# A change to a kernel

A Trainium2 kernel in Tile. Each change is traced through the code before it is run; then its result is given, and at the end why.

## The inputs

From the reference program:

~~~python
D_MODEL = 1024
BATCH = 1
SEQ = 1024
DEPTH = 1
GRID_W = 64
HEAD_DIM = 64
N_HEADS_DIL = 8
N_HEADS_NA = 8
WIDTH_DIL = N_HEADS_DIL * HEAD_DIM
WIDTH_NA = N_HEADS_NA * HEAD_DIM
DIL_PATTERNS = ((128, 1), (512, 4), (2048, 16))
QUERY_BLOCK = 64
NA_ROWS_MAX = 8
NA_COLS = 16
T5_BUCKETS = 32
T5_MAX_DISTANCE = 1024
D_FF = 2816
CONV_WIDTH = 3
RMS_EPS = 1e-6
IN_SPLITS = (WIDTH_DIL, WIDTH_DIL, WIDTH_DIL, WIDTH_NA, WIDTH_NA, WIDTH_NA, D_MODEL, D_MODEL)
IN_COLS = sum(IN_SPLITS)
kernel_name = "hybrid_dilated_neighbourhood_gated_encoder"
_drawn_inputs = setup_inputs
def setup_inputs(seed: int = 0) -> dict:
    key = jax.random.key(seed)
    ks = jax.random.split(key, 20)
    f32 = jnp.float32
    nrm = lambda k, shape, s: (jax.random.normal(k, shape, f32) * s)
    return {
        "x": nrm(ks[0], (BATCH, SEQ, D_MODEL), 1.0),
        "c": nrm(ks[1], (BATCH, D_MODEL), 1.0),
        "w_ada": nrm(ks[2], (DEPTH, D_MODEL, 6 * D_MODEL), D_MODEL ** -0.5),
        "b_ada": nrm(ks[3], (DEPTH, 6 * D_MODEL), 0.02),
        "g_mix": 1.0 + nrm(ks[4], (DEPTH, D_MODEL), 0.02),
        "w_in": nrm(ks[5], (DEPTH, D_MODEL, IN_COLS), D_MODEL ** -0.5),
        "rel_bias": nrm(ks[6], (T5_BUCKETS, N_HEADS_DIL), 0.5),
        "na_rpb": nrm(ks[7], (DEPTH, N_HEADS_NA, 2 * NA_ROWS_MAX - 1, 2 * NA_COLS - 1), 0.5),
        "w_branch_dil": nrm(ks[8], (DEPTH, WIDTH_DIL, D_MODEL), WIDTH_DIL ** -0.5),
        "w_branch_na": nrm(ks[9], (DEPTH, WIDTH_NA, D_MODEL), WIDTH_NA ** -0.5),
        "w_out": nrm(ks[10], (DEPTH, D_MODEL, D_MODEL), D_MODEL ** -0.5),
        "g_ffn": 1.0 + nrm(ks[11], (DEPTH, D_MODEL), 0.02),
        "w_up": nrm(ks[12], (DEPTH, D_MODEL, 2 * D_FF), D_MODEL ** -0.5),
        "conv_w": nrm(ks[13], (DEPTH, CONV_WIDTH, 2 * D_FF), CONV_WIDTH ** -0.5),
        "conv_b": nrm(ks[14], (DEPTH, 2 * D_FF), 0.01),
        "w_down": nrm(ks[15], (DEPTH, D_FF, D_MODEL), D_FF ** -0.5),
        "g_final": 1.0 + nrm(ks[16], (D_MODEL,), 0.02),
    }
def setup_inputs(seed=0):
    import zlib
    import numpy as np
    out = dict(_drawn_inputs(seed))
    spreads = {}
    factors = {'g_mix': 8.0, 'g_ffn': 4.053, 'conv_b': 21.502, 'g_final': 8.289}
    for name, (base, spread) in spreads.items():
        noise = np.random.default_rng([zlib.crc32(name.encode()), seed]).standard_normal(out[name].shape)
        drawn = base * np.exp(spread * noise) if base else spread * noise
        out[name] = __import__('jax').numpy.asarray(drawn.astype(out[name].dtype))
    for name, factor in factors.items():
        out[name] = (out[name] * factor).astype(out[name].dtype)
    return out
~~~

## The kernel

This version passes the check below. Parts that the changes do not touch are left out, as marked.

~~~python
import math
import numpy as np
import concourse.bass as bass
from concourse import mybir
FT = mybir.dt.float32
FR = mybir.dt.float32r
AF = mybir.ActivationFunctionType
OP = mybir.AluOpType
PSUM = bass.MemoryType.PSUM
DRAM = bass.MemoryType.DRAM
S = 1024
D = 1024
KT = 8
FF = 22
EPS = 1e-6
NEG = -1e30
BIG = 3.0e38
NA_T0 = (0, 2, 6, 10)
NA_NC = (6, 8, 8, 6)
NA_W = 2688
def hybrid_encoder(tc, xT, c, w_ada, small, w_in, p1_bias, p23_bias, na_bias, ln2_mult, ident, w_br, w_out,
                   w_up, w_down, out):
    nc = tc.nc
    act, dve, pool, pe, sp = nc.scalar, nc.vector, nc.gpsimd, nc.tensor, nc.sync
    const = tc.alloc_tile_pool(name="const", bufs=1)
    wpool = tc.alloc_tile_pool(name="w", bufs=2)
    dram = tc.alloc_tile_pool(name="scr", bufs=1, space=DRAM)
    def f(ap):
        return ap.bitcast(FT)
    idt = const.tile([128, 128], FT, name="idt")
    sp.dma_start(idt, ident)
    sm = const.tile([128, 248], FT, name="sm")
    cs = const.tile([128, KT], FT, name="cs")
    sp.dma_start(cs, c)
    ones = const.tile([128, 1], FT, name="ones")
    dve.memset(ones, 1.0)
    ada = const.tile([128, 48], FT, name="ada")
    am1 = const.tile([128, KT], FT, name="am1")
    am2 = const.tile([128, KT], FT, name="am2")
    b_ada, g_mix, g_ffn, g_fin = sm[:, 0:48], sm[:, 48:56], sm[:, 56:64], sm[:, 64:72]
    conv = sm[:, 72:248].rearrange("p (j m) -> p j m", j=4)
    def split(raw, hi, lo, lo_eng):
        act.activation(hi, raw, AF.Copy)
        lo_eng.tensor_tensor(lo, raw, f(hi), OP.subtract)
    def weights(src, lo_eng, n=KT):
        raw = wpool.tile([128, KT, 128], FT, name="wraw")
        sp.dma_start(raw[:, :n], src)
        hi = wpool.tile([128, KT, 128], FR, name="whi")
        lo = wpool.tile([128, KT, 128], FR, name="wlo")
        split(raw[:, :n], hi[:, :n], lo[:, :n], lo_eng)
        return hi, lo
    def product(psum, w, m, cols, ks, first=True, last=True):
        whi, wlo = w
        mhi, mlo = m
        n = len(ks)
        for i, (kw, km) in enumerate(ks):
            pe.matmul(psum, whi[:, kw], mhi[:, km, cols], start=first and i == 0, stop=False)
            pe.matmul(psum, whi[:, kw], mlo[:, km, cols], start=False, stop=False)
            pe.matmul(psum, wlo[:, kw], mhi[:, km, cols], start=False, stop=last and i == n - 1)
    own = [(k, k) for k in range(KT)]
    halves = [slice(0, 512), slice(512, 1024)]
    hpool = tc.alloc_tile_pool(name="h", bufs=1, side="right")
    h = [hpool.tile([128, KT, S], FR, name=n) for n in ("hhi", "hlo")]
    ps_g = tc.alloc_tile_pool(name="psg", bufs=2, space=PSUM)
    qkpool = tc.alloc_tile_pool(name="qk", bufs=3)
    def sq_sums(pcol, parts, t0, n):
        for t in range(n):
            for i, sq in enumerate(parts):
                pe.matmul(pcol[:, t:t + 1], sq[:, (t0 + t) * 128:(t0 + t + 1) * 128], ones, start=i == 0,
                          stop=i == len(parts) - 1)
    def rstd_of(pcol, work, n):
        r = work.tile([128, KT], FT, name="rs", bufs=2)
        dve.tensor_scalar(r[:, :n], pcol[:, :n], 1.0 / D, EPS, OP.mult, OP.add)
        act.activation(r[:, :n], r[:, :n], AF.Sqrt)
        dve.reciprocal(r[:, :n], r[:, :n])
        return r
    def bcast(r, psum_pool, tag, n=4):
        pb = psum_pool.tile([128, 512], FT, name="pbc", tag=tag)
        for t in range(n):
            pe.transpose(pb[:, t * 128:(t + 1) * 128], r[:, t:t + 1].to_broadcast([128, 128]), idt)
        return pb
    def modulate(xn, hi, lo, a, b, work, lo_eng):
        act.activation(hi, xn, AF.Identity, bias=b, scale=a)
        t = work.tile([128, xn.shape[-1]], FT, name="mt", bufs=4)
        dve.tensor_scalar(t, xn, a, b, OP.mult, OP.add)
        lo_eng.tensor_tensor(lo, t, f(hi), OP.subtract)
    def ada_chunk(j, work, psum_pool, n_dve):
        wt = [work.tile([128, 4, 512], FT, name="wada", bufs=4) for _ in range(2)]
        for q in range(4):
            sp.dma_start(wt[q // 2][:, 2 * (q % 2):2 * (q % 2) + 2], w_ada[j][:, 2 * q:2 * q + 2])
        acc = work.tile([128, 512], FT, name="adacc", bufs=2)
# ... lines 92 to 99 left out
        pa = psum_pool.tile([128, 4], FT, name="pada", tag="pc", bufs=1)
# ... lines 101 to 104 left out
    with tc.tile_pool(name="start", bufs=2) as work, tc.tile_pool(name="psst", bufs=1, space=PSUM) as ps_s:
        sig = work.tile([128, KT], FT, name="sig", bufs=1)
        act.activation(sig, cs, AF.Sigmoid)
        dve.tensor_tensor(cs, cs, sig, OP.mult)
        x = work.tile([128, KT, S], FT, name="x", bufs=1)
        sqt = work.tile([128, 4, 512], FT, name="sqt", tag="wada", bufs=4).rearrange("p a b -> p (a b)")
        sums = [sqt[:, :S], sqt[:, S:]]
        for k in range(KT):
            sp.dma_start(x[:, k], xT[k])
            for cols in halves:
                acc = sums[k // 4][:, cols]
                if k % 4 == 0:
                    act.activation(acc, x[:, k, cols], AF.Square)
                else:
                    sq = work.tile([128, 512], FT, name="mt", bufs=4)
                    act.activation(sq, x[:, k, cols], AF.Square)
                    (pool if k < 4 else dve).tensor_tensor(acc, acc, sq, OP.add)
        pcol = ps_s.tile([128, KT], FT, name="pcol")
        sq_sums(pcol, sums, 0, KT)
        sp.dma_start(sm, small)
        r = rstd_of(pcol, work, KT)
        for hf in range(2):
            pb = bcast(r[:, 4 * hf:], ps_s, "pbc")
            bc = work.tile([128, 512], FT, name="mt", bufs=4)
            act.activation(bc, pb, AF.Copy)
            for k in range(KT):
                (pool if k % 3 == 2 else dve).tensor_tensor(x[:, k, halves[hf]], x[:, k, halves[hf]], bc, OP.mult)
        for j in (2, 0, 3, 1):
            ada_chunk(j, work, ps_s, 6)
            if j < 2:
                ks = slice(4 * j, 4 * j + 4)
                dve.scalar_tensor_tensor(am1[:, ks], ada[:, 8 + 4 * j:12 + 4 * j], 1.0, g_mix[:, ks], OP.add, OP.mult)
                for hf in range(2):
                    for k in range(4 * j, 4 * j + 4):
                        modulate(x[:, k, halves[hf]], h[0][:, k, halves[hf]], h[1][:, k, halves[hf]],
                                 am1[:, k:k + 1], ada[:, k:k + 1], work, pool if k % 2 == 1 else dve)
    def qk_tiles(br, pr):
        qt, kt = ((0, 4), (12, 16))[br]
        qs = [qkpool.tile([128, S], FR, name="qs") for _ in range(2)]
        ks = [qkpool.tile([128, S], FR, name="ks") for _ in range(2)]
        kl = qkpool.tile([128, S], FR, name="kl", bufs=2)
        w = weights(w_in[qt + pr], pool)
        for cols in halves:
            p = ps_g.tile([128, 512], FT, name="pj")
# ... lines 149 to 161 left out
        if br == 0:
            for i in range(2):
                q = qkpool.tile([128, S], FR, name="qb", bufs=2)
# ... lines 165 to 170 left out
        for cols in halves:
            p = ps_g.tile([128, 512], FT, name="pj")
# ... lines 173 to 179 left out
    va_s = dram.tile([S, 512], FT, name="vas")
    va_b = dram.tile([9, 128, 512], FT, name="vab")
    vb_c = dram.tile([S, 512], FT, name="vbc")
    vb_s = [dram.tile([64 * n, 512], FT, name=f"vb{cb}") for cb, n in enumerate(NA_NC)]
    g_scr = dram.tile([16, 128, S], FT, name="gs")
    o_scr = [dram.tile([4, 128, S], FT, name=n) for n in ("oa", "ob")]
    def va_load(head, work):
        cc = slice(64 * head, 64 * head + 64)
        vr = work.tile([128, 17, 64], FT, name="vr", bufs=1)
        sp.dma_start(vr[:, 0:8], va_s.rearrange("(t p) n -> p t n", p=128)[:, :, cc])
        sp.dma_start(vr[:, 8:15], va_b[1:8].rearrange("j p n -> p j n")[:, :, cc])
        for x_, j in ((15, 0), (16, 8)):
            sp.dma_start(vr[0:64, x_], va_b[j, 0:64, cc])
        return vr
    def va_chunks(cc):
        v4 = va_s.rearrange("(r t) n -> r t n", r=4)[:, :, cc]
        for r in range(4):
            sp.dma_start(va_b[1:8, 32 * r:32 * r + 32, cc], v4[r, 16:240].rearrange("(j p) n -> j p n", p=32))
        for j, t0 in ((0, 0), (8, 240)):
            sp.dma_start(va_b[j, 0:64, cc].rearrange("(r p) n -> r p n", r=4), v4[:, t0:t0 + 16])
    def vb_load(head, work):
        cc = slice(64 * head, 64 * head + 64)
        vr = work.tile([128, 17, 64], FT, name="vr", bufs=1)
        for cb in range(4):
            n = NA_NC[cb]
            sp.dma_start(vr[:16 * n, 4 * cb:4 * cb + 4], vb_s[cb].rearrange("(g p) n -> p g n", g=4)[:, :, cc])
        return vr
    def vb_chunks(cc):
        for cb in range(4):
            t0, n = NA_T0[cb], NA_NC[cb]
            for r in range(4):
                sp.dma_start(vb_s[cb].rearrange("(w r t) n -> r w t n", r=4, t=n)[r, :, :, cc],
                             vb_c[256 * r:256 * r + 256, cc].rearrange("(w t) n -> w t n", t=16)[:, t0:t0 + n])
    with tc.tile_pool(name="vph", bufs=2, reuse_waits="tile") as work, tc.tile_pool(name="psv", bufs=1, space=PSUM, reuse_waits="tile") as ps_s:
        qk = qk_tiles(0, 0)
        for br, t0 in ((0, 8), (1, 20)):
            for hv in range(2):
                hi = work.tile([128, KT, 256], FR, name="vwh")
                lo = work.tile([128, KT, 256], FR, name="vwl")
                for t in range(2):
                    raw = wpool.tile([128, KT, 128], FT, name="wraw")
                    sp.dma_start(raw, w_in[t0 + 2 * hv + t])
                    split(raw, hi[:, :, t * 128:(t + 1) * 128], lo[:, :, t * 128:(t + 1) * 128], pool)
                for st in range(8):
                    p = ps_s.tile([128, 256], FT, name="pv", bufs=4)
# ... lines 225 to 229 left out
                    vs = work.tile([128, 256], FT, name="vs", bufs=4)
# ... lines 231 to 236 left out
    ps_a = tc.alloc_tile_pool(name="psa", bufs=2, space=PSUM, reuse_waits="tile")
    def finish_o(po, dst):
        act.activation(dst, po[64:128], AF.Copy)
        dve.tensor_tensor(dst, po[0:64], dst, OP.add)
    def block_chunks(b):
        lo, hi = 32 * b - 16, 32 * b + 16
        if b == 0:
            return ((16, 48), (0, 16)), 192, 192
        if b == 7:
            return ((240, 256), (208, 240)), 0, 192
        return ((lo, hi), (hi, hi + 32)), 64, 256
    def attend_dil(pr, qk, work):
        qs, ks, kl, qb = qk
        u = [work.tile([128, S], FT, name=n) for n in ("u1", "u23")]
        st = work.tile([128, 2, 4, 8], FT, name="st")
        for i in range(2):
# ... lines 253 to 256 left out
            bt = work.tile([128, 768], FT, name="bias", bufs=2)
# ... lines 258 to 261 left out
            vv = work.tile([128, 17, 128], FR, name="vv")
            for m, cs_ in ((128, slice(0, 15)), (64, slice(15, 17))):
                act.activation(vv[:m, cs_, 0:64], vr[:m, cs_], AF.Copy)
                pool.tensor_tensor(vv[:m, cs_, 64:128], vr[:m, cs_], f(vv[:m, cs_, 0:64]), OP.subtract)
            def softmax(d, bias, pp, mi, li):
                dve.tensor_tensor_reduce(pp, d, bias, -1.0, BIG, OP.add, OP.min, mi)
                act.activation(pp, pp, AF.Exp, bias=mi, scale=-1.0, accum_out=li)
            def split_t(pt, m=128, c0=0, c1=512, tt=None):
                th, tl = tt or (work.tile([128, 512], FR, name="th", bufs=3), work.tile([128, 512], FR, name="tl", bufs=3))
                act.activation(th[:m, c0:c1], pt[:m, c0:c1], AF.Copy)
                dve.tensor_tensor(tl[:m, c0:c1], pt[:m, c0:c1], f(th[:m, c0:c1]), OP.subtract)
                return th, tl
            for r in range(4):
                s = ps_a.tile([128, 512], FT, name="S")
                P = work.tile([128, 2, 256], FT, name="P", bufs=5)
# ... lines 277 to 284 left out
                pt = ps_a.tile([128, 512], FT, name="T")
# ... lines 286 to 290 left out
                if r % 2 == 0:
                    po = ps_a.tile([128, 512], FT, name="O")
# ... lines 293 to 301 left out
            for n, bs in enumerate(((0, 7), (1, 2), (3, 4), (5, 6))):
                s = ps_a.tile([128, 512], FT, name="S")
                P = work.tile([128, 2, 256], FT, name="P", bufs=5)
# ... lines 305 to 319 left out
                for js in ([grp] if n < 3 else [(4, 5), (6, 7)]):
                    pt = ps_a.tile([128, 512], FT, name="T")
# ... lines 322 to 335 left out
                    for j in js:
# ... lines 337 to 339 left out
                        for part in parts:
                            z = part[0] // 4
                            fresh = po[z] is None
                            if fresh:
                                po[z] = ps_a.tile([128, 512], FT, name="O")
# ... lines 345 to 353 left out
        xs = work.tile([128, 2, 2, 8], FT, name="xs")
# ... lines 355 to 357 left out
        fa = work.tile([128, 2, 2, 8], FT, name="fa")
        fb = work.tile([128, 2, 2, 8], FT, name="fb")
        fl = work.tile([128, 2, 8], FT, name="fl")
# ... lines 361 to 370 left out
        fx = work.tile([128, 2, 8], FT, name="fx")
# ... lines 372 to 374 left out
        for g, fac in ((0, fa[:, 0]), (1, fx)):
            for z in range(2):
                fw = work.tile([128, 4, 2, 64], FT, name="P", bufs=5)
                act.activation(fw, fac[:, :, 4 * z:4 * z + 4].rearrange("p i b -> p b i")
                               .rearrange("p b (i o) -> p b i o", o=1).to_broadcast([128, 4, 2, 64]), AF.Copy)
                pt = ps_a.tile([128, 512], FT, name="T")
# ... lines 381 to 389 left out
    def attend_na(pr, qk, work):
        qs, ks, kl, qb = qk
        oT = work.tile([128, S], FT, name="u1")
        for i in range(2):
# ... lines 394 to 396 left out
            st = work.tile([128, 2, 8], FT, name="stb")
            vr = vb_load(head, work)
            vv = work.tile([128, 17, 128], FR, name="vv")
# ... lines 400 to 404 left out
            for cb in range(4):
                t0, n = NA_T0[cb], NA_NC[cb]
                kn = 48 * n
                bt = work.tile([128, 768], FT, name="bias", bufs=2)
                sp.dma_start(bt[:, :2 * kn], na_bias[head][:, col:col + 2 * kn])
                P = work.tile([128, 2, 384], FT, name="P", bufs=5)
                for R in range(2):
                    s = ps_a.tile([128, 512], FT, name="S")
# ... lines 413 to 428 left out
            for pair in ((0, 3), (1, 2)):
# ... lines 430 to 433 left out
                for sp4 in spots:
                    pt = ps_a.tile([128, 512], FT, name="T")
                    for x_, (cb, g, R) in enumerate(sp4):
                        pe.transpose(pt[:m, 128 * x_:128 * x_ + 128], pn[cb][:, R, m * (g - R):m * (g - R) + m], idt)
                    th = work.tile([128, 512], FR, name="th", bufs=3)
                    tl = work.tile([128, 512], FR, name="tl", bufs=3)
# ... lines 440 to 442 left out
                po = ps_a.tile([128, 512], FT, name="O")
# ... lines 444 to 457 left out
    def gate_tile(t, work):
        w = weights(w_in[24 + t], pool)
        for cols in halves:
            p = ps_g.tile([128, 512], FT, name="pj")
            product(p, w, h, cols, own)
            g = work.tile([128, 512], FT, name="gs")
            act.activation(g, p, AF.Copy)
            sp.dma_start(g_scr[t][:, cols], g)
    with tc.tile_pool(name="at", bufs=2, reuse_waits="tile") as work:
        lnm = work.tile([128, 384], FT, name="lnm", bufs=1)
        sp.dma_start(lnm, ln2_mult)
        for n in range(8):
            (attend_dil, attend_na)[n // 4](n % 4, qk, work)
# ... lines 471 to 473 left out
            gate_tile(2 * n + 1, work)
    ps_a.release()
    qkpool.release()
    ps_g.release()
    hpool.release()
    ps = tc.alloc_tile_pool(name="ps", bufs=1, space=PSUM, reuse_waits="tile")
    mxpool = tc.alloc_tile_pool(name="mx", bufs=1, side="right", reuse_waits="tile")
    x2 = mxpool.tile([128, KT, S], FT, name="x2")
    mpool = tc.alloc_tile_pool(name="mg", bufs=1, side="right", reuse_waits="tile")
    ms = [mpool.tile([128, KT, S], FR, name=n) for n in ("mhi", "mlo")]
    with tc.tile_pool(name="gate", bufs=1, reuse_waits="tile") as work:
        o = [None, None]
        for br in range(2):
            if br == 0:
                raw = work.tile([128, 512], FT, name="oraw", bufs=6)
            o[br] = [work.tile([128, 4, S], FR, name=f"o{br}{n}") for n in ("hi", "lo")]
            for hf in range(2):
                for pr in range(4):
                    if br + hf + pr:
                        raw = work.tile([128, 512], FT, name="oraw", bufs=6)
                    sp.dma_start(raw, o_scr[br][pr][:, halves[hf]])
                    split(raw, o[br][0][:, pr, halves[hf]], o[br][1][:, pr, halves[hf]], dve)
        for m in range(KT):
            w = weights(w_br[m], pool)
            for hf in range(2):
                sg = []
                for br in range(2):
                    g = work.tile([128, 512], FT, name="g", bufs=4)
                    sp.dma_start(g, g_scr[8 * br + m][:, halves[hf]])
                    act.activation(g, g, AF.Sigmoid)
                    p = ps.tile([128, 512], FT, name="pj", bufs=6)
                    product(p, w, o[br], halves[hf], [(4 * br + k, k) for k in range(4)])
                    dve.tensor_tensor(g, p, g, OP.mult)
                    sg.append(g)
                dve.tensor_tensor(sg[0], sg[0], sg[1], OP.add)
                split(sg[0], ms[0][:, m, halves[hf]], ms[1][:, m, halves[hf]], dve)
    h2pool = tc.alloc_tile_pool(name="h2", bufs=1, reuse_waits="tile")
    h2 = [h2pool.tile([128, KT, S], FR, name=n) for n in ("h2hi", "h2lo")]
    with tc.tile_pool(name="mix", bufs=4, reuse_waits="tile") as work:
        for hf in range(2):
            cols = halves[hf]
            sqa = work.tile([128, 512], FT, name="sqa", bufs=2)
            for m in range(KT):
                w = weights(w_out[m], pool)
                xr = work.tile([128, 512], FT, name="mt")
                sp.dma_start(xr, xT[m][:, cols])
                p = ps.tile([128, 512], FT, name="pj", bufs=6)
                product(p, w, ms, cols, own)
                xx = x2[:, m, cols]
                dve.scalar_tensor_tensor(xx, p, ada[:, 16 + m:17 + m], xr, OP.mult, OP.add)
                sq = sqa if m == 0 else work.tile([128, 512], FT, name="mt")
                act.activation(sq, xx, AF.Square)
                if 0 < m < KT - 1:
                    pool.tensor_tensor(sqa, sqa, sq, OP.add)
            pcol = ps.tile([128, KT], FT, name="pcol")
            sq_sums(pcol, (sqa, sq), 0, 4)
            bc = bcast(rstd_of(pcol, work, 4), ps, "pbc")
            for k in range(KT):
                xn = work.tile([128, 512], FT, name="mt")
                dve.tensor_tensor(xn, x2[:, k, cols], bc, OP.mult)
                modulate(xn, h2[0][:, k, cols], h2[1][:, k, cols], am2[:, k:k + 1],
                         ada[:, 24 + k:25 + k], work, pool if k % 3 == 2 else dve)
    mpool.release()
    with tc.tile_pool(name="ffn", bufs=2, reuse_waits="tile") as work:
        def up(t):
            w = weights(w_up[t], pool)
            y = work.tile([128, S], FT, name="cv", bufs=3)
            ph = []
            for hf in range(2):
                p = ps.tile([128, 512], FT, name="pj", bufs=6)
                product(p, w, h2, halves[hf], own)
                act.activation(y[:, halves[hf]], p, AF.Identity, bias=conv[:, 3, t:t + 1], scale=conv[:, 1, t:t + 1])
                ph.append(p)
            w0, w2 = conv[:, 0, t:t + 1], conv[:, 2, t:t + 1]
            def tap(dst, src, wt):
                dve.scalar_tensor_tensor(y[:, dst], src, wt, y[:, dst], OP.mult, OP.add)
            tap(slice(256, 768), ph[0], w0)
            tap(slice(768, 1024), ph[1][:, 0:256], w0)
            tap(slice(1, 256), ph[1][:, 256:511], w0)
            tap(slice(0, 256), ph[0][:, 256:512], w2)
            tap(slice(256, 768), ph[1], w2)
            tap(slice(768, 1023), ph[0][:, 1:256], w2)
            return y
        groups = [range(0, 6), range(6, 12), range(12, 17), range(17, 22)]
        def down(gi, acts, hfs):
            fs = groups[gi]
            n = len(fs)
            for m in range(KT):
                w = weights(w_down[m][:, fs[0]:fs[-1] + 1], pool, n)
                for hf in hfs:
                    p = ps.tile([128, 512], FT, name="pj", bufs=6)
                    for i in range(n):
                        ahi, alo = acts[i]
                        pe.matmul(p, w[0][:, i], ahi[:, halves[hf]], start=i == 0, stop=False)
                        pe.matmul(p, w[0][:, i], alo[:, halves[hf]], start=False, stop=False)
                        pe.matmul(p, w[1][:, i], ahi[:, halves[hf]], start=False, stop=i == n - 1)
                    xx = x2[:, m, halves[hf]]
                    dve.scalar_tensor_tensor(xx, p, ada[:, 40 + m:41 + m], xx, OP.mult, OP.add)
                    if len(hfs) == 1:
                        sq = work.tile([128, 512], FT, name="sq" if m else "sqa")
                        if m == 0:
                            sqa = sq
                        act.activation(sq, xx, AF.Square)
                        if 0 < m < KT - 1:
                            pool.tensor_tensor(sqa, sqa, sq, OP.add)
            if len(hfs) == 1:
                pcol = ps.tile([128, KT], FT, name="pcol")
                sq_sums(pcol, (sqa, sq), 0, 4)
                bc = bcast(rstd_of(pcol, work, 4), ps, "pbc")
                for m in range(KT):
                    xx = x2[:, m, halves[hfs[0]]]
                    dve.scalar_tensor_tensor(xx, xx, g_fin[:, m:m + 1], bc, OP.mult, OP.mult)
                    sp.dma_start(out[m][:, halves[hfs[0]]], xx)
        for gi, fs in enumerate(groups):
            acts = []
            for ft in fs:
                yv = up(ft)
                yg = up(FF + ft)
                act.activation(yg, yg, AF.Gelu_apprx_tanh)
                dve.tensor_tensor(yv, yv, yg, OP.mult)
                ahi = work.tile([128, S], FR, name="ahi", bufs=8)
                alo = work.tile([128, S], FR, name="alo", bufs=8)
                split(yv, ahi, alo, dve)
                acts.append((ahi, alo))
            if gi < len(groups) - 1:
                down(gi, acts, (0, 1))
            else:
                down(gi, acts, (0,))
                down(gi, acts, (1,))
    h2pool.release()
    for p in (mxpool, ps, dram, wpool, const):
        p.release()
_POS = np.array([4 * t + r for r in range(4) for t in range(256)])
def _bucket(rel):
    n, exact = 16, 8
    a = np.abs(rel)
    af = np.maximum(a, 1).astype(np.float32)
    large = exact + (np.log(af / np.float32(exact)) / np.float32(math.log(1024 / exact))
                     * np.float32(n - exact)).astype(np.int32)
    large = np.minimum(large, n - 1)
    return np.where(rel > 0, n, 0) + np.where(a < exact, a, large)
def _p1_index():
    p = np.arange(128)[:, None]
    def window(u0, u1):
        r, u = np.divmod(np.arange(4 * (u1 - u0)), u1 - u0)
        rel = 4 * (u0 + u - 16 - p % 32) + r - p // 32
        return np.where(np.abs(rel) <= 64, _bucket(rel), 32)
    return np.concatenate([window(32, 48), window(0, 32), window(32, 64), window(16, 32)], axis=1)
def _p23_index():
    p, u = np.arange(128)[:, None], np.arange(384)[None, :]
    dt = u - 128 - p
    near, far = np.abs(dt) <= 64, dt % 4 == 0
    return np.where(near | far, _bucket(4 * dt), 32), np.where(near & far, math.log(2.0), 0.0).astype(np.float32)
# ... lines 627 to 640 left out
def _rows(w):
    k, n = w.shape[0] // 128, w.shape[1] // 128
    return w.reshape(k, 128, n, 128).transpose(2, 1, 0, 3)
def _cols(v):
    return v.reshape(-1, 128).T
def _layout(x, c, w_ada, b_ada, g_mix, w_in, rel_bias, na_rpb, w_branch_dil, w_branch_na, w_out, g_ffn, w_up, conv_w,
            conv_b, w_down, g_final):
    neg = np.full((8, 1), NEG, np.float32)
# ... lines 649 to 668 left out
def kernel(**inputs):
# ... lines 670 to 675 left out
    args = {k: nc.dram_tensor(k, v.shape, mybir.dt.from_np(v.dtype), kind="ExternalInput").ap()
            for k, v in arrays.items()}
    out = nc.dram_tensor("out", (KT, 128, S), FT, kind="ExternalOutput").ap()
# ... lines 679 to 686 left out
~~~

## The check

Each version is built for the chip and then run in the instruction-level simulator with its race detector on. The run must end, and the outputs must be finite and agree with the reference within bounds. A version can fail by a data race, a semaphore race, a deadlock, NaN or inf, wrong values, a read of memory that it has not written, or a refusal by the build. The simulator fills memory that was never written with NaN and refuses most reads of bytes that still belong to an earlier tile. Tile gives a tile its slot at its first write; tiles of one tag take their slots in the order in which the code first writes them, while other ready work may be reordered; a deadlock over slots is found when the kernel is built.

## Change 1, to the kernel above

~~~diff
--- before.py
+++ after.py
@@ -1,3 +1,4 @@
+import contextlib
 import math
 import numpy as np
 import concourse.bass as bass
@@ -68,8 +69,12 @@
             for i, sq in enumerate(parts):
                 pe.matmul(pcol[:, t:t + 1], sq[:, (t0 + t) * 128:(t0 + t + 1) * 128], ones, start=i == 0,
                           stop=i == len(parts) - 1)
-    def rstd_of(pcol, work, n):
-        r = work.tile([128, KT], FT, name="rs", bufs=2)
+    def add_sums(pcol, sq, first):
+        for t in range(4):
+            pe.matmul(pcol[:, t:t + 1], sq[:, t * 128:(t + 1) * 128], ones, start=first, stop=not first,
+                      skip_group_check=True)
+    def rstd_of(pcol, n):
+        r = wpool.tile([128, KT], FT, name="rs", bufs=2)
         dve.tensor_scalar(r[:, :n], pcol[:, :n], 1.0 / D, EPS, OP.mult, OP.add)
         act.activation(r[:, :n], r[:, :n], AF.Sqrt)
         dve.reciprocal(r[:, :n], r[:, :n])
@@ -122,7 +127,7 @@
         pcol = ps_s.tile([128, KT], FT, name="pcol")
         sq_sums(pcol, sums, 0, KT)
         sp.dma_start(sm, small)
-        r = rstd_of(pcol, work, KT)
+        r = rstd_of(pcol, KT)
         for hf in range(2):
             pb = bcast(r[:, 4 * hf:], ps_s, "pbc")
             bc = work.tile([128, 512], FT, name="mt", bufs=4)
@@ -479,6 +484,9 @@
     ps = tc.alloc_tile_pool(name="ps", bufs=1, space=PSUM, reuse_waits="tile")
     mxpool = tc.alloc_tile_pool(name="mx", bufs=1, side="right", reuse_waits="tile")
     x2 = mxpool.tile([128, KT, S], FT, name="x2")
+    for cols in halves:
+        for m in range(KT):
+            sp.dma_start(x2[:, m, cols], xT[m][:, cols])
     mpool = tc.alloc_tile_pool(name="mg", bufs=1, side="right", reuse_waits="tile")
     ms = [mpool.tile([128, KT, S], FR, name=n) for n in ("mhi", "mlo")]
     with tc.tile_pool(name="gate", bufs=1, reuse_waits="tile") as work:
@@ -507,43 +515,203 @@
                     sg.append(g)
                 dve.tensor_tensor(sg[0], sg[0], sg[1], OP.add)
                 split(sg[0], ms[0][:, m, halves[hf]], ms[1][:, m, halves[hf]], dve)
-    h2pool = tc.alloc_tile_pool(name="h2", bufs=1, reuse_waits="tile")
-    h2 = [h2pool.tile([128, KT, S], FR, name=n) for n in ("h2hi", "h2lo")]
-    with tc.tile_pool(name="mix", bufs=4, reuse_waits="tile") as work:
-        for hf in range(2):
-            cols = halves[hf]
-            sqa = work.tile([128, 512], FT, name="sqa", bufs=2)
-            for m in range(KT):
-                w = weights(w_out[m], pool)
-                xr = work.tile([128, 512], FT, name="mt")
-                sp.dma_start(xr, xT[m][:, cols])
-                p = ps.tile([128, 512], FT, name="pj", bufs=6)
-                product(p, w, ms, cols, own)
-                xx = x2[:, m, cols]
-                dve.scalar_tensor_tensor(xx, p, ada[:, 16 + m:17 + m], xr, OP.mult, OP.add)
-                sq = sqa if m == 0 else work.tile([128, 512], FT, name="mt")
-                act.activation(sq, xx, AF.Square)
-                if 0 < m < KT - 1:
-                    pool.tensor_tensor(sqa, sqa, sq, OP.add)
-            pcol = ps.tile([128, KT], FT, name="pcol")
-            sq_sums(pcol, (sqa, sq), 0, 4)
-            bc = bcast(rstd_of(pcol, work, 4), ps, "pbc")
-            for k in range(KT):
-                xn = work.tile([128, 512], FT, name="mt")
-                dve.tensor_tensor(xn, x2[:, k, cols], bc, OP.mult)
-                modulate(xn, h2[0][:, k, cols], h2[1][:, k, cols], am2[:, k:k + 1],
-                         ada[:, 24 + k:25 + k], work, pool if k % 3 == 2 else dve)
+    def operand(t, hi, lo, lo_eng):
+        act.activation(hi, t, AF.Copy)
+        lo_eng.tensor_tensor(lo, t, f(hi), OP.subtract)
+    STEPS = (("11", "B11"), ("S2", "T2"), ("S1", "T1"), ("S3", "T3"), ("12", "B21"), ("S4", "B22"), ("22", "T4"))
+    names = tuple(b for _, b in STEPS)
+    def a_operands(raw, n, work, st):
+        a11, a12, a21, a22 = raw[0][:, 0], raw[0][:, 1], raw[1][:, 0], raw[1][:, 1]
+        ws = big([128, 2, n, 128])
+        S2, S1 = ws[:, 0], ws[:, 1]
+        def pair(src, names, hi, lo):
+            split(src, hi, lo, pool)
+            for i, name in enumerate(names):
+                st[name] = (hi[:, i], lo[:, i])
+        pool.tensor_tensor(S1, a21, a22, OP.add)
+        pool.tensor_tensor(S2, S1, a11, OP.subtract)
+        pool.tensor_tensor(a21, a11, a21, OP.subtract)
+        hi, lo = (wpool.tile([128, KT, 128], FR, name=t).rearrange("p (a b) m -> p a b m", a=2)[:, :, :n]
+                  for t in ("whi", "wlo"))
+        pair(raw[0], ("11", "12"), hi, lo)
+        yield
+        hi, lo = (work.tile([128, 2, n, 128], FR, name=t, bufs=3) for t in ("wsh", "wsl"))
+        pair(ws, ("S2", "S1"), hi, lo)
+        dve.tensor_tensor(a12, a12, S2, OP.subtract)
+        yield
+        hi, lo = (work.tile([128, 2, n, 128], FR, name=t, bufs=3) for t in ("wsh", "wsl"))
+        pair(raw[1], ("S3", "22"), hi, lo)
+        yield
+        s4 = big([128, 2, n, 128], FR)
+        pair(raw[0][:, 1:2], ("S4",), s4[:, 0:1], s4[:, 1:2])
+        yield
+    def products(st, n, moving, done, seq=range(7)):
+        p, c = {}, {}
+        def bank(x_):
+            p[x_] = ps.tile([128, 512], FT, name="pj", bufs=6)
+            return p[x_]
+        def tmp(x_):
+            c[x_] = keep.tile([128, 512], FT, name="wc", bufs=3)
+            return c[x_]
+        for j in seq:
+            a, b = STEPS[j]
+            x_ = "abcdacd"[j]
+            psum = bank(x_) if j < 4 else p[x_]
+            whi, wlo = st[a]
+            for k in range(n):
+                bhi, blo = moving(b, k)
+                pe.matmul(psum, whi[:, k], bhi, start=j < 4 and k == 0, stop=False, skip_group_check=True)
+                pe.matmul(psum, whi[:, k], blo, start=False, stop=False, skip_group_check=True)
+                pe.matmul(psum, wlo[:, k], bhi, start=False, stop=k == n - 1, skip_group_check=True)
+                if k == 1:
+                    yield -1
+            if j == 0:
+                act.activation(tmp("t"), psum, AF.Copy)
+            elif j == 1:
+                dve.tensor_tensor(c["t"], psum, c["t"], OP.add)
+            elif j == 2:
+                dve.tensor_tensor(tmp("v"), psum, c["t"], OP.add)
+            elif j == 3:
+                dve.tensor_tensor(c["v"], psum, c["v"], OP.add)
+                done(1, 1, c["v"])
+            elif j == 4:
+                done(0, 0, psum)
+            elif j == 5:
+                dve.tensor_tensor(psum, psum, c["t"], OP.add)
+                done(0, 1, psum)
+            else:
+                dve.tensor_tensor(c["t"], psum, c["t"], OP.add)
+                done(1, 0, c["t"])
+            yield j
+    def reserve(tile_pool, tags):
+        for name, size, bufs in tags:
+            tile_pool.tile([128, size // 4], FT, name=name, bufs=bufs)
+    keep = tc.alloc_tile_pool(name="keep", bufs=1, reuse_waits="tile")
+    reserve(keep, (("wc", 2048, 3), ("big", 4096, 9)))
+    def big(shape, dtype=FT):
+        return keep.tile(shape, dtype, name="big", bufs=9)
+    G = 3
+    movs = {g0: {} for g0 in range(0, 9, G)}
+    rest = (9, 10, 20, 21)
+    def moved(n, src):
+        hi, lo = ((work2 if n in ("B11", "T2", "T1") or n + e == "T3h" else work1).tile(
+            [128, 512], FR, name=n + e, bufs=G) for e in "hl")
+        operand(src, hi, lo, dve)
+        return hi, lo
+    def a_load(i):
+        ra = big([128, S])
+        sp.dma_start(ra, a_scr[i])
+        return ra
+    def b_operands(g0, mov):
+        ra = [[a_load(i + 11 * j) for j in range(2)] for i in range(g0, g0 + G)]
+        b = [(r[0][:, :512], r[0][:, 512:], r[1][:, :512], r[1][:, 512:]) for r in ra]
+        mov["B11"] = [moved("B11", b[k][0]) for k in range(G)]
+        yield
+        t2 = []
+        mov["T2"] = []
+        for k in range(G):
+            b11, b12, b21, b22 = b[k]
+            t = work2.tile([128, 512], FT, name="tt", bufs=G)
+            t2.append(t)
+            dve.tensor_tensor(b11, b12, b11, OP.subtract)
+            dve.tensor_tensor(t, b22, b11, OP.subtract)
+            mov["T2"].append(moved("T2", t))
+            dve.tensor_tensor(b12, b22, b12, OP.subtract)
+        yield
+        mov["T1"] = [moved("T1", b[k][0]) for k in range(G)]
+        yield
+        mov["T3"] = [moved("T3", b[k][1]) for k in range(G)]
+        yield
+        mov["B21"] = [moved("B21", b[k][2]) for k in range(G)]
+        for k in range(G):
+            dve.tensor_tensor(b[k][2], b[k][2], t2[k], OP.subtract)
+        yield
+        mov["B22"] = [moved("B22", b[k][3]) for k in range(G)]
+        yield
+        mov["T4"] = [moved("T4", b[k][2]) for k in range(G)]
+        yield
+    def end_operands(ends):
+        ra = [a_load(i) for i in rest]
+        spots = [(hf, i) for hf in range(2) for i in range(4)]
+        for j in range(7):
+            for x_, (hf, i) in enumerate(spots):
+                if x_ // G == j:
+                    ends[hf, i] = moved(names[j], ra[i][:, halves[hf]])
+            yield
+    def acc(m, hf, src):
+        xx = x3[:, m, halves[hf]]
+        dve.scalar_tensor_tensor(xx, src, ada[:, 40 + m:41 + m], xx, OP.mult, OP.add)
+    jobs = [(g0, q) for g0 in range(0, 9, G) for q in range(4)]
+    def down_load(g0, q):
+        raw = []
+        for i in range(2):
+            r = wpool.tile([128, KT, 128], FT, name="wraw").rearrange("p (a b) m -> p a b m", a=2)[:, :, :G]
+            sp.dma_start(r, w_down[q + 4 * i].rearrange("p (a b) m -> p a b m", a=2)[:, :, g0:g0 + G])
+            raw.append(r)
+        return raw
+    oppool = tc.alloc_tile_pool(name="ops", bufs=1, reuse_waits="tile")
+    ops = {n: [oppool.tile([128, 4, 512], FR, name=n + e) for e in ("hi", "lo")] for n in ("B21", "B11")}
+    early = tc.alloc_tile_pool(name="early", bufs=1, reuse_waits="tile")
+    x_scr = dram.tile([128, KT, S], FT, name="xs")
+    a_scr = dram.tile([FF, 128, S], FT, name="as")
+    shift2 = ada[:, 24:32]
+    dshift = am1[:, :4]
+    dve.tensor_tensor(dshift, shift2[:, 4:], shift2[:, :4], OP.subtract)
+    def shifted(src, b, hi, lo):
+        act.activation(hi, src, AF.Identity, bias=b)
+        dve.scalar_tensor_tensor(lo, src, b, f(hi), OP.add, OP.subtract)
+    def out_tile(hf, m, sqa, scaled):
+        cols = halves[hf]
+        w = weights(w_out[m], dve)
+        p = ps.tile([128, 512], FT, name="pj", bufs=6)
+        product(p, w, ms, cols, own)
+        xx = x2[:, m, cols]
+        dve.scalar_tensor_tensor(xx, p, ada[:, 16 + m:17 + m], xx, OP.mult, OP.add)
+        sp.dma_start(x_scr[:, m, cols], xx)
+        sq = sqa if m == 0 else keep.tile([128, 512], FT, name="wc", bufs=3)
+        act.activation(sq, xx, AF.Square)
+        act.activation(scaled, xx, AF.Copy, scale=am2[:, m:m + 1])
+        if 0 < m < KT - 1:
+            pool.tensor_tensor(sqa, sqa, sq, OP.add)
+        return sq
+    def up_load(t):
+        raw = []
+        for i in range(2):
+            r = big([128, KT, 128]) if t % 2 else wpool.tile([128, KT, 128], FT, name="wraw")
+            sp.dma_start(r, w_up[t + FF * i])
+            raw.append(r.rearrange("p (a b) m -> p a b m", a=2))
+        return raw
+    raw = [big([128, 2, 512]) for _ in range(4)]
+    m1 = [raw[k // 2][:, k % 2] for k in range(KT)]
+    m2 = [x2[:, k, :512] for k in range(KT)]
+    sq2 = early.tile([128, 2, 512], FT, name="sq2")
+    for m in range(KT):
+        sq = out_tile(0, m, sq2[:, 0], m1[m])
+    pcol = ps.tile([128, KT], FT, name="pcol")
+    add_sums(pcol, sq2[:, 0], True)
+    add_sums(pcol, sq, False)
+    bc = bcast(rstd_of(pcol, 4), ps, "pbc")
+    for k in range(KT):
+        dve.tensor_tensor(m1[k], m1[k], bc, OP.mult)
+        hi, lo = ops[("B11", "B21")[k // 4]]
+        shifted(m1[k], shift2[:, k:k + 1], hi[:, k % 4], lo[:, k % 4])
+    for m in range(KT - 1):
+        out_tile(1, m, sq2[:, 1], m2[m])
+    sts = [{} for _ in range(FF)]
+    late_mm = contextlib.ExitStack()
+    late_mm.enter_context(tc.manual_schedule(engines={pe.engine}))
+    sq = out_tile(1, KT - 1, sq2[:, 1], m2[KT - 1])
     mpool.release()
-    with tc.tile_pool(name="ffn", bufs=2, reuse_waits="tile") as work:
-        def up(t):
-            w = weights(w_up[t], pool)
-            y = work.tile([128, S], FT, name="cv", bufs=3)
-            ph = []
-            for hf in range(2):
-                p = ps.tile([128, 512], FT, name="pj", bufs=6)
-                product(p, w, h2, halves[hf], own)
-                act.activation(y[:, halves[hf]], p, AF.Identity, bias=conv[:, 3, t:t + 1], scale=conv[:, 1, t:t + 1])
-                ph.append(p)
+    oppool2 = tc.alloc_tile_pool(name="ops2", bufs=1, side="right", reuse_waits="tile")
+    for n in ("T2", "T1", "T3"):
+        ops[n] = [oppool2.tile([128, 4, 512], FR, name=n + e) for e in ("hi", "lo")]
+    late = x2.bitcast(FR)
+    ops["B22"] = [late[:, 4 * i:4 * i + 4, 512:] for i in range(2)]
+    ops["T4"] = [late[:, 4 * i:4 * i + 4, :512] for i in range(2)]
+    with tc.tile_pool(name="up", bufs=2, reuse_waits="tile") as work:
+        def conv_in(y, t, hf, src):
+            act.activation(y[:, halves[hf]], src, AF.Identity, bias=conv[:, 3, t:t + 1], scale=conv[:, 1, t:t + 1])
+        def conv_taps(y, t, ph):
             w0, w2 = conv[:, 0, t:t + 1], conv[:, 2, t:t + 1]
             def tap(dst, src, wt):
                 dve.scalar_tensor_tensor(y[:, dst], src, wt, y[:, dst], OP.mult, OP.add)
@@ -553,55 +721,149 @@
             tap(slice(0, 256), ph[0][:, 256:512], w2)
             tap(slice(256, 768), ph[1], w2)
             tap(slice(768, 1023), ph[0][:, 1:256], w2)
-            return y
-        groups = [range(0, 6), range(6, 12), range(12, 17), range(17, 22)]
-        def down(gi, acts, hfs):
-            fs = groups[gi]
-            n = len(fs)
-            for m in range(KT):
-                w = weights(w_down[m][:, fs[0]:fs[-1] + 1], pool, n)
-                for hf in hfs:
-                    p = ps.tile([128, 512], FT, name="pj", bufs=6)
-                    for i in range(n):
-                        ahi, alo = acts[i]
-                        pe.matmul(p, w[0][:, i], ahi[:, halves[hf]], start=i == 0, stop=False)
-                        pe.matmul(p, w[0][:, i], alo[:, halves[hf]], start=False, stop=False)
-                        pe.matmul(p, w[1][:, i], ahi[:, halves[hf]], start=False, stop=i == n - 1)
-                    xx = x2[:, m, halves[hf]]
-                    dve.scalar_tensor_tensor(xx, p, ada[:, 40 + m:41 + m], xx, OP.mult, OP.add)
-                    if len(hfs) == 1:
-                        sq = work.tile([128, 512], FT, name="sq" if m else "sqa")
-                        if m == 0:
-                            sqa = sq
-                        act.activation(sq, xx, AF.Square)
-                        if 0 < m < KT - 1:
-                            pool.tensor_tensor(sqa, sqa, sq, OP.add)
-            if len(hfs) == 1:
-                pcol = ps.tile([128, KT], FT, name="pcol")
-                sq_sums(pcol, (sqa, sq), 0, 4)
-                bc = bcast(rstd_of(pcol, work, 4), ps, "pbc")
-                for m in range(KT):
-                    xx = x2[:, m, halves[hfs[0]]]
-                    dve.scalar_tensor_tensor(xx, xx, g_fin[:, m:m + 1], bc, OP.mult, OP.mult)
-                    sp.dma_start(out[m][:, halves[hfs[0]]], xx)
-        for gi, fs in enumerate(groups):
-            acts = []
-            for ft in fs:
-                yv = up(ft)
-                yg = up(FF + ft)
-                act.activation(yg, yg, AF.Gelu_apprx_tanh)
-                dve.tensor_tensor(yv, yv, yg, OP.mult)
-                ahi = work.tile([128, S], FR, name="ahi", bufs=8)
-                alo = work.tile([128, S], FR, name="alo", bufs=8)
-                split(yv, ahi, alo, dve)
-                acts.append((ahi, alo))
-            if gi < len(groups) - 1:
-                down(gi, acts, (0, 1))
-            else:
-                down(gi, acts, (0,))
-                down(gi, acts, (1,))
-    h2pool.release()
-    for p in (mxpool, ps, dram, wpool, const):
+        def up_products(t, st, seq=range(7)):
+            u, ys = [{}, {}], {i: big([128, S]) for i in range(2) if t == FF - 1}
+            def done(i, hf, src):
+                if i not in ys:
+                    ys[i] = big([128, S])
+                u[i][hf] = src
+                conv_in(ys[i], t + FF * i, hf, src)
+                if len(u[i]) == 2:
+                    conv_taps(ys[i], t + FF * i, u[i])
+                if len(u[0]) + len(u[1]) == 4:
+                    act.activation(ys[1], ys[1], AF.Gelu_apprx_tanh)
+                    dve.tensor_tensor(ys[0], ys[0], ys[1], OP.mult)
+                    sp.dma_start(a_scr[t], ys[0])
+            return products(st, 4, lambda n, k: (ops[n][0][:, k], ops[n][1][:, k]), done, seq)
+        raw = {t: up_load(t) for t in range(2)}
+        prep = [a_operands(raw.pop(t), 4, work, sts[t]) for t in range(2)]
+        next(prep[0])
+        next(prep[1])
+        for _ in range(3):
+            next(prep[0])
+        next(prep[1])
+        gens = [up_products(t, sts[t], (0, 4, 1, 2, 3, 5, 6)) for t in range(2)]
+        def advance(g):
+            for j in g:
+                if j >= 0:
+                    return j
+        pcol = ps.tile([128, KT], FT, name="pcol")
+        add_sums(pcol, sq2[:, 1], True)
+        next(gens[0])
+        add_sums(pcol, sq, False)
+        advance(gens[0])
+        bc = bcast(rstd_of(pcol, 4), ps, "pbc")
+        advance(gens[1])
+        advance(gens[0])
+        advance(gens[1])
+        t2 = [t[:, i] for t in (big([128, 2, 512]), early.tile([128, 2, 512], FT, name="t2", tag="sq2"))
+              for i in range(2)]
+        def t_scale(k):
+            for i in (k, 4 + k):
+                dve.tensor_tensor(m2[i], m2[i], bc, OP.mult)
+        def t_diffs(k):
+            dve.tensor_tensor(m1[k], m2[k], m1[k], OP.subtract)
+            dve.tensor_tensor(t2[k], m2[4 + k], m1[k], OP.subtract)
+        def t_split(n, k, src, b):
+            shifted(src, b, ops[n][0][:, k], ops[n][1][:, k])
+        with tc.manual_schedule(engines={act.engine, dve.engine, pool.engine}):
+            for k in range(5):
+                if k < 4:
+                    t_scale(k)
+                    t_diffs(k)
+                if k:
+                    t_split("T2", k - 1, t2[k - 1], shift2[:, 3 + k:4 + k])
+            for k in range(4):
+                pool.tensor_tensor(m2[k], m2[4 + k], m2[k], OP.subtract)
+                operand(m1[k], ops["T1"][0][:, k], ops["T1"][1][:, k], dve)
+            for k in range(4):
+                t_split("T3", k, m2[k], dshift[:, k:k + 1])
+                pool.tensor_tensor(m1[4 + k], m1[4 + k], t2[k], OP.subtract)
+            for k in range(4):
+                t_split("B22", k, m2[4 + k], shift2[:, 4 + k:5 + k])
+            for k in range(4):
+                operand(m1[4 + k], ops["T4"][0][:, k], ops["T4"][1][:, k], pool)
+        for g in gens:
+            advance(g)
+        late_mm.close()
+        for t in range(FF):
+            nxt = iter(())
+            if t + 2 < FF:
+                raw[t + 2] = up_load(t + 2)
+            if 0 < t < FF - 1:
+                nxt = a_operands(raw.pop(t + 1), 4, work, sts[t + 1])
+                next(nxt)
+            elif t == 0:
+                nxt = prep[1]
+            for j in gens[t] if t < 2 else up_products(t, sts[t]):
+                if j in (((2, 5), (2, 3, 5))[t] if t < 2 else (1, 2, 5)):
+                    next(nxt, None)
+                if t == FF - 1 and j == 3:
+                    oppool2.release()
+                    work2 = tc.alloc_tile_pool(name="down2", bufs=1, side="right", reuse_waits="tile")
+                    reserve(work2, [(n + e, 2048, G) for n in ("B11", "T2", "T1") for e in "hl"]
+                            + [("tt", 2048, G), ("T3h", 2048, G)])
+                    more = b_operands(0, movs[0])
+                    for _ in range(3):
+                        next(more)
+    early.release()
+    oppool.release()
+    x3 = x2
+    for q in range(4):
+        for m, cols in ((q + 4, halves[1]), (q, halves[0]), (q, halves[1]), (q + 4, halves[0])):
+            sp.dma_start(x3[:, m, cols], x_scr[:, m, cols])
+    work1 = tc.alloc_tile_pool(name="down", bufs=1, reuse_waits="tile")
+    reserve(work1, [("wsh", 3072, 3), ("wsl", 3072, 3)]
+            + [(n, 2048, G) for n in ("B21h", "B21l", "B22h", "B22l", "T3l", "T4h", "T4l")])
+    ends = {}
+    sts = [{} for _ in jobs]
+    first = a_operands(down_load(*jobs[0]), G, work1, sts[0])
+    for _ in range(4):
+        next(first)
+        next(more)
+    for n, (g0, q) in enumerate(jobs):
+        nxt = iter(())
+        if n + 1 < len(jobs):
+            nxt = a_operands(down_load(*jobs[n + 1]), G, work1, sts[n + 1])
+        more = iter(())
+        if q == 3:
+            more = b_operands(g0 + G, movs[g0 + G]) if g0 + G < 9 else end_operands(ends)
+        for j in products(sts[n], G, lambda b, k: movs[g0][b][k], lambda i, hf, src: acc(q + 4 * i, hf, src)):
+            if j in (0, 1, 2, 5):
+                next(nxt, None)
+            if j >= 0:
+                next(more, None)
+    for hf in range(2):
+        cols = halves[hf]
+        for m in range(KT):
+            raw = wpool.tile([128, KT, 128], FT, name="wraw")
+            sp.dma_start(raw[:, :4].rearrange("p (a b) m -> p a b m", a=2),
+                         w_down[m].rearrange("p (a b) m -> p a b m", a=2)[:, :, 9:11])
+            whi = wpool.tile([128, KT, 128], FR, name="whi")
+            wlo = wpool.tile([128, KT, 128], FR, name="wlo")
+            split(raw[:, :4], whi[:, :4], wlo[:, :4], dve)
+            p = ps.tile([128, 512], FT, name="pj", bufs=6)
+            for i in range(4):
+                ahi, alo = ends[hf, i]
+                pe.matmul(p, whi[:, i], ahi, start=i == 0, stop=False)
+                pe.matmul(p, whi[:, i], alo, start=False, stop=False)
+                pe.matmul(p, wlo[:, i], ahi, start=False, stop=i == 3)
+            acc(m, hf, p)
+            sq = keep.tile([128, 512], FT, name="wc", bufs=3) if m else work2.tile([128, 512], FT, name="tt", bufs=G)
+            if m == 0:
+                sqa = sq
+            act.activation(sq, x3[:, m, cols], AF.Square)
+            if 0 < m < KT - 1:
+                pool.tensor_tensor(sqa, sqa, sq, OP.add)
+        pcol = ps.tile([128, KT], FT, name="pcol")
+        add_sums(pcol, sqa, True)
+        add_sums(pcol, sq, False)
+        bc = bcast(rstd_of(pcol, 4), ps, "pbc")
+        for m in range(KT):
+            xx = x3[:, m, cols]
+            dve.scalar_tensor_tensor(xx, xx, g_fin[:, m:m + 1], bc, OP.mult, OP.mult)
+            sp.dma_start(out[m][:, cols], xx)
+    for p in (work2, mxpool, work1, keep, ps, dram, wpool, const):
         p.release()
 _POS = np.array([4 * t + r for r in range(4) for t in range(256)])
 def _bucket(rel):
~~~

### Trace

1. The hunks in order.
 - `import contextlib`: used for `late_mm`.
 - `add_sums` is new and writes `pcol[:, 0:4]`. `rstd_of` now takes `r` from `wpool` tag `rs`, and its start-phase call loses an argument.
 - `x2` is loaded from `xT` by 16 DMAs before the gate.
 - The `mix` block and `h2` are replaced. The new parts are `operand`, `STEPS`, `a_operands`, `products`, pool `keep` (tags `wc` x3, `big` x9), `b_operands`, `end_operands`, `ops`, `early`, `x_scr`, `a_scr`, `out_tile` and the `T` operands. PSUM tags are `pj` x6, `pcol` and `pbc`.
 - The up and down stages become seven-product schemes, with `work1`, `work2`, `x3` and a last loop over the remaining rows.

2. `x2` load. `sp.dma_start(x2[:, m, cols], xT[m][:, cols])` writes each of 16 blocks. `out_tile` then does `dve.scalar_tensor_tensor(xx, p, ada[...], xx, ...)`, so every block is written before it is read. The old `xr` tile carried the same values. Closed by the 2 x 8 loop.

3. Space in the up phase, in bytes per partition.
 - const: 512+992+32+32+192+32+32 = 1824.
 - wpool: 3 x 8192 + 2 x 32 = 24640.
 - `x2` 32768, `keep` 6144+36864 = 43008, `ops` 32768, `sq2` 4096, `ops2` 49152, `wsh`/`wsl` 6 x 4096 = 24576.
 - The total is 212832 against about 208 KiB (224 less 16 KiB), so it just fits.
 - Down phase: 1824+24640+32768+43008, plus `work1` 18432+43008, plus `work2` 49152, is 212832 again. It fits.
 - Before `mpool.release()`: 1824+24640+32768+65536+43008+32768+4096 = 204640. It fits.

4. PSUM space: six `pj`, one `pcol` and one `pbc` make eight banks. At t = 0 the live `pj` tiles are a0, a1, b0, b1, c0 and d0, which is six. c1 of `gens[1]` needs a slot that `conv_taps` of `gens[0]` frees, and that does not depend on `gens[1]`. No cycle shows.

5. Is the seven-product algebra right? S1 = A21+A22, S2 = S1-A11, S3 = A11-A21, S4 = A12-S2. T1 = B12-B11, T2 = B22-T1, T3 = B22-B12, T4 = B21-T2.
 - `t` = A11B11 + S2T2. `v` = S1T1 + t + S3T3, given to (1,1).
 - Bank a gathers A11B11 + A12B21 for (0,0). Bank c gathers S1T1 + S4B22, plus `t`, for (0,1). Bank d gathers S3T3 + A22T4, plus `t`, for (1,0).
 - These are the four correct blocks. The matmul starts `j < 4 and k == 0` open one group in each of four separate banks, so none clears another's bits.
 - The shifts agree: T2 takes shift[4+k], T3 takes `dshift`, and T1 and T4 take none.

6. Aliasing in `x2`. `ops["T4"]` is `x2[..., :512]` and `m2` is the same bytes. The `T3` and `B22` splits read `m2[k]` and `m2[4+k]` before `operand(m1[4 + k], ops["T4"]...)` writes there. The residual was stored by `sp.dma_start(x_scr[:, m, cols], xx)` and is reloaded into `x3`. Tile tracks those accesses, and the order in the code is right.

7. `add_sums`, first call in `hf` 0:
 `pe.matmul(pcol[:, t:t + 1], ..., ones, start=first, stop=not first, skip_group_check=True)` for t = 0..3.
 The old `sq_sums` ran both parts for one column before it went to the next. Here all four columns are started first, and the second parts come in another call. Does column 0 still hold a bit when its second part arrives?
 All four columns lie in the one bank of `pcol`, and each output spans all 128 partitions, so all four quadrants. The Trainium skill's PSUM page states that a matmul with the first flag clears the bits, not the data, of the whole 2 KiB bank on the quadrants it writes.
 - t = 0, start: bit 0 set.
 - t = 1, start: all bits cleared, bit 1 set.
 - t = 2, start: all cleared, bit 2 set.
 - t = 3, start: all cleared, bit 3 set.
 The data of columns 0 to 2 are intact but their bits are clear.

8. `add_sums(pcol, sq, False)`: `start=False` for t = 0..3. Columns 0, 1 and 2 find a clear bit and overwrite, so they hold only the sum from `sq` (m = 7). Column 3 finds its bit set and adds. The same PSUM page says this raises no error on the chip. `skip_group_check=True` asks that the groups not be checked.
 Could another order save it? The two matmuls of one column are ordered by the write to the same bytes. The code order is the four starts and then the four additions. The second use sits inside `tc.manual_schedule(engines={pe.engine})`, which holds that order for the PE. Between its two calls stands `next(gens[0])`, whose matmuls go to a `pj` bank and do not touch these bits.

9. Size of the error. `sqa` sums m = 0..6 and `sq` holds m = 7, so columns 0 to 2 lose about seven eighths of the sum of squares. `rstd_of` then gives about sqrt(8) = 2.8 times the right value for 384 of every 512 tokens. It stays finite, because one block's squares are positive and EPS is added.
 The last loop calls `add_sums(pcol, sqa, True)` and `add_sums(pcol, sq, False)` too. The result multiplies the output directly in `dve.scalar_tensor_tensor(xx, xx, g_fin[:, m:m + 1], bc, ...)`, so three quarters of the tokens come out about 2.8 times too large.

10. Other places.
 - `wc` has three slots. The last `sq` is read by the second `add_sums` before the tiles of both generators need all three, and the two `t` tiles and one `v` then fit.
 - `big`: m1 4, raw of t = 1 2, ws 2 and s4 1 make nine. The tenth, for `t2`, waits on `ws` of t = 0, which `pair` has read.
 - GpSimd operands of `pool.tensor_tensor` are all in SBUF. `dve.tensor_tensor(psum, psum, c["t"])` has one PSUM input.
 - `reserve` makes tiles that are never written or read; they only size the tags.
 - `a_scr[t]` for t = 0..21 is written by `sp.dma_start(a_scr[t], ys[0])`. `b_operands(0, ...)` reads rows 0..2 and 11..13 at t = 21, after their writes.
 - `rest` covers rows 9, 10, 20 and 21. The weights `[:, :, 9:11]` with a = 2 match that order.

11. Weighing. The lost partial sums of steps 7 to 9 happen on every order the code allows, at all three pairs of `add_sums` calls, and give finite values with a large scale error. The space sums are tight but fit, and no race, cycle or unwritten read was found in the printed lines. The forecast is wrong values. What remains uncertain is a stop at build over the tight space or the many slots.

Verdict before the run: it gives wrong values (chance of passing: 4 in 100).

### Result

The version deadlocked.

~~~text
DeadlockException: Deadlock detected!
Tile wsh_8947 (needed by I-8949, InstActivation from kernel.py::44) is waiting for a slot of tag 'wsh' (without tag= or offset=, a tile's tag is its name) of pool 'up' (bufs=3); all of that tag's slots are held by wsh_8737, wsh_8742, wsh_8749.
Tile wraw_9111 (needed by I-9112, InstDMACopy from kernel.py::681) is waiting for a slot of tag 'wraw' (without tag= or offset=, a tile's tag is its name) of pool 'w' (bufs=2); all of that tag's slots are held by wraw_8928, wraw_8930.
Tile big_8830 (needed by I-8837, InstTensorTensor from kernel.py::766) is waiting for a slot of tag 'big' (without tag= or offset=, a tile's tag is its name) of pool 'keep' (bufs=9); all of that tag's slots are held by big_8065, big_8066, big_8067, big_8068, big_8717, big_8719, big_8746, big_8814, big_8828.
If the tiles on a line above must be live at the same time, raise bufs= for their tag or give some of them another tag.
  line 941, in kernel: with tile.TileContext(nc, schedule_with_timeline_sim=True) as tc:
~~~

## Trying a fix

`big_8830` is the tile behind `t2`. The nine `big` slots are held by the four `m1` tiles (8065 to 8068), raw weights of t = 1 (8717, 8719), `s4` of t = 0 (8746) and both generators' first `ys` tiles (8814, 8828). `m1` and `s4` wait for work behind `t2`. Of the raw pair, 8719 waits for `wsh_8947`, whose three slots wait for products with the T operands, hence for `t2`; 8717 waits for the split into `s4` of t = 1, a `big` tile that comes after `t2`. `wraw_9111` queues behind. The three early `next(prep[0])` calls set it off. Step 10 left out `ys`. One holder must come later; `s4` is first needed at j = 5 and the pools have next to no bytes to spare, so its step moves behind the T block. By steps 7 and 8, `add_sums` must also open its bank once.

~~~diff
--- before.py
+++ after.py
@@ -72,5 +72,5 @@
     def add_sums(pcol, sq, first):
         for t in range(4):
-            pe.matmul(pcol[:, t:t + 1], sq[:, t * 128:(t + 1) * 128], ones, start=first, stop=not first,
+            pe.matmul(pcol[:, t:t + 1], sq[:, t * 128:(t + 1) * 128], ones, start=first and t == 0, stop=not first,
                       skip_group_check=True)
     def rstd_of(pcol, n):
@@ -740,5 +740,5 @@
         next(prep[0])
         next(prep[1])
-        for _ in range(3):
+        for _ in range(2):
             next(prep[0])
         next(prep[1])
@@ -784,4 +784,5 @@
             for k in range(4):
                 operand(m1[4 + k], ops["T4"][0][:, k], ops["T4"][1][:, k], pool)
+        next(prep[0])
         for g in gens:
             advance(g)
~~~

At `t2` the live `big` tiles become four, two and two, so `t2` takes the ninth slot. The later `s4` can take a slot that the T block frees, and its split precedes `up_load(2)`, which needs its `wraw` slot. No bytes are added. With one start per bank, columns 1 to 3 first overwrite clear bits and then add. The risk is a later slot cycle or wrong value that the build stop hid; the printed down phase counts at most nine. Chance of passing: 68 in 100.

The patched version was refused by the build.

~~~text
DOES NOT COMPILE: [INTERNAL_ERROR] [NCC_INLA001] Unhandled exception with message: === BIR verification failed ===
Reason: Instruction output is consumed by FP32r matmult I-8967 but is not rounded to FP32r
Instruction: I-7314
Opcode: DMACopy
Instruction Source: (DMACopy: I-7314)Source Kernel "kernel:"File "kernel.py",line 489
Output index: 0
Argument AP:
Access Pattern: [[8192,128],[1,512]]
Offset: 0
Memory Location: {x2_7313}@SB<0,196576>(128x32768)#Internal DebugInfo: <x2_7313||[128, 8, 1024]>
[cut]
~~~

### A second try, on top of the first

The run shows the slot deadlock gone; a fault that it hid now shows. The verifier refuses DMACopy I-7314, which writes 512 elements at offset 0 of `x2_7313`: the first `xT` load. A float32r matmul, I-8967, consumes that memory location, but a DMA of float32 does not round. The change set this off with `late = x2.bitcast(FR)`, which puts the B22 and T4 operands into the tile that the loads, `xx` and `m2` write as float32. The message is cut after its first frames. A repair must give these operands float32r tiles without adding bytes. Column halves give two tags of 16384 bytes: B22 can follow the stored second half, and T4 the first half once the T3 and B22 splits have read `m2`. `x3` then needs new float32 tiles of both tags.

~~~diff
--- before.py
+++ after.py
@@ -484,8 +484,8 @@
     ps = tc.alloc_tile_pool(name="ps", bufs=1, space=PSUM, reuse_waits="tile")
     mxpool = tc.alloc_tile_pool(name="mx", bufs=1, side="right", reuse_waits="tile")
-    x2 = mxpool.tile([128, KT, S], FT, name="x2")
-    for cols in halves:
+    x2 = [mxpool.tile([128, KT, 512], FT, name=n) for n in ("xa", "xb")]
+    for hf in range(2):
         for m in range(KT):
-            sp.dma_start(x2[:, m, cols], xT[m][:, cols])
+            sp.dma_start(x2[hf][:, m], xT[m][:, halves[hf]])
     mpool = tc.alloc_tile_pool(name="mg", bufs=1, side="right", reuse_waits="tile")
     ms = [mpool.tile([128, KT, S], FR, name=n) for n in ("mhi", "mlo")]
@@ -640,5 +640,5 @@
             yield
     def acc(m, hf, src):
-        xx = x3[:, m, halves[hf]]
+        xx = x3[hf][:, m]
         dve.scalar_tensor_tensor(xx, src, ada[:, 40 + m:41 + m], xx, OP.mult, OP.add)
     jobs = [(g0, q) for g0 in range(0, 9, G) for q in range(4)]
@@ -666,5 +666,5 @@
         p = ps.tile([128, 512], FT, name="pj", bufs=6)
         product(p, w, ms, cols, own)
-        xx = x2[:, m, cols]
+        xx = x2[hf][:, m]
         dve.scalar_tensor_tensor(xx, p, ada[:, 16 + m:17 + m], xx, OP.mult, OP.add)
         sp.dma_start(x_scr[:, m, cols], xx)
@@ -684,5 +684,5 @@
     raw = [big([128, 2, 512]) for _ in range(4)]
     m1 = [raw[k // 2][:, k % 2] for k in range(KT)]
-    m2 = [x2[:, k, :512] for k in range(KT)]
+    m2 = [x2[0][:, k] for k in range(KT)]
     sq2 = early.tile([128, 2, 512], FT, name="sq2")
     for m in range(KT):
@@ -706,7 +706,7 @@
     for n in ("T2", "T1", "T3"):
         ops[n] = [oppool2.tile([128, 4, 512], FR, name=n + e) for e in ("hi", "lo")]
-    late = x2.bitcast(FR)
-    ops["B22"] = [late[:, 4 * i:4 * i + 4, 512:] for i in range(2)]
-    ops["T4"] = [late[:, 4 * i:4 * i + 4, :512] for i in range(2)]
+    for n, tag in (("B22", "xb"), ("T4", "xa")):
+        late = mxpool.tile([128, KT, 512], FR, name="late", tag=tag)
+        ops[n] = [late[:, 4 * i:4 * i + 4] for i in range(2)]
     with tc.tile_pool(name="up", bufs=2, reuse_waits="tile") as work:
         def conv_in(y, t, hf, src):
@@ -810,8 +810,8 @@
     early.release()
     oppool.release()
-    x3 = x2
+    x3 = [mxpool.tile([128, KT, 512], FT, name="x3", tag=n) for n in ("xa", "xb")]
     for q in range(4):
-        for m, cols in ((q + 4, halves[1]), (q, halves[0]), (q, halves[1]), (q + 4, halves[0])):
-            sp.dma_start(x3[:, m, cols], x_scr[:, m, cols])
+        for m, hf in ((q + 4, 1), (q, 0), (q, 1), (q + 4, 0)):
+            sp.dma_start(x3[hf][:, m], x_scr[:, m, halves[hf]])
     work1 = tc.alloc_tile_pool(name="down", bufs=1, reuse_waits="tile")
     reserve(work1, [("wsh", 3072, 3), ("wsl", 3072, 3)]
@@ -854,5 +854,5 @@
             if m == 0:
                 sqa = sq
-            act.activation(sq, x3[:, m, cols], AF.Square)
+            act.activation(sq, x3[hf][:, m], AF.Square)
             if 0 < m < KT - 1:
                 pool.tensor_tensor(sqa, sqa, sq, OP.add)
@@ -862,5 +862,5 @@
         bc = bcast(rstd_of(pcol, 4), ps, "pbc")
         for m in range(KT):
-            xx = x3[:, m, cols]
+            xx = x3[hf][:, m]
             dve.scalar_tensor_tensor(xx, xx, g_fin[:, m:m + 1], bc, OP.mult, OP.mult)
             sp.dma_start(out[m][:, cols], xx)
~~~

All writers of the two `late` tiles are now the float32r outputs of `shifted` and `operand`, so the verifier has no unrounded writer there. The tags still total 32768 bytes. Each `late` tile waits for its half's last use, which comes earlier in the code, so no slot cycle arises. The remaining risk is another build rule or a wrong value in the down phase, which has not yet been simulated. Chance of passing: 72 in 100.

The patched version passed the check.

The run confirms the whole: the deadlock and the refusal are gone and the outputs agree, in the simulator, not on a chip. The patch cures both faults. It gives up the early preparation of `s4` for t = 0 and the single `x2` tile: a late operand now waits for its half's last use, and the `x3` loads for the late tile's. For the refusal, the values that the matmuls read do not change: `shifted` and `operand` already wrote those bytes as float32r through the bitcast, and the patch gives them tiles of their own, whose writers the verifier accepts. No run tested the `add_sums` line alone. The printed code shows no further place to mend.

## Why change 1 failed

The deciding rule is the task's: a slot is taken at first write, in code order within a tag, and a cycle over slots is found when the kernel is built. Before the change no `big` tag was shared by interleaved generators, so no such cycle could close.

The second rule is the one in the verifier's message: output consumed by an FP32r matmul has to be rounded to FP32r. It named a load into `x2` whose data had long been replaced when B22 and T4 were written. The second patch passed with the operands in the same slots but in tiles of their own, so a later rounded write did not clear the earlier float32 writer of the same tile. Before the change `x2` held float32 alone, and the split operands had float32r tiles of their own.

The third is in steps 7 and 8: groups that are open together in one bank and quadrant can have only one start between them, on the first matmul issued there. `sq_sums` was safe because it finished each column before starting the next.

On a chip. The build stops while the instructions are being ordered, so no program exists and nothing reaches a chip.

The trace in hindsight. Step 10 went wrong. It counted "m1 4, raw of t = 1 2, ws 2 and s4 1 make nine" and let `t2` wait for `ws` of t = 0. Both `ws` tiles do leave, but the two `ys` tiles allocated by step 4 of `(0, 4, 1, 2, 3, 5, 6)` were left out of the count. Following the `advance` and `next` lines on `gens` before `t2` into `done` gives nine again. It also did not ask what the raw weights and the three `wsh` tiles wait for.

Step 4 is wrong on its banks too: bank b is last read by the step 1 add into `c["t"]`, so b0 can serve c1 without `conv_taps`.

Step 6 checked the bytes and the order in `x2` but not the dtypes of its writers, and so passed over the refusal that the deadlock hid.

Steps 7 to 9 named a further fault, the four starts of `add_sums` in one bank. By the Trainium skill's PSUM page it is real, though no run met it: both builds stopped before any value was computed. The patched version removes it with `start=first and t == 0`. The verdict rested on it because step 11 repeated that no cycle was found.

To carry over. When generators interleave allocation with consumption over one shared tag, list each tile first written before the contested one, callbacks such as `done` included, and trace each holder's last reader back for a dependence on that tile. When a tile is reused through a bitcast, check the dtype of all its writers as well as their order.
